# A change to a kernel

A Trainium2 kernel in raw Bass. Each change is traced through the code before it is run; then its result is given, and at the end why.

## The inputs

From the reference program:

~~~python
D_MODEL = 1024
BATCH = 1
SEQ = 1024
DEPTH = 2
RET_HEADS = 4
RET_DK = 128
RET_DV = 256
RET_CHUNK = 128
RET_QK_W = RET_HEADS * RET_DK
RET_V_W = RET_HEADS * RET_DV
DN_HEADS = 8
DN_DK = 128
DN_DV = 128
DN_CHUNK = 64
DN_QK_W = DN_HEADS * DN_DK
DN_V_W = DN_HEADS * DN_DV
CONV_K = 4
CONV_W = 2 * DN_QK_W + DN_V_W
ROPE_BASE = 10000.0
EPS = 1e-6
SPLITS = (RET_QK_W, RET_QK_W, RET_V_W, RET_V_W,
          DN_QK_W, DN_QK_W, DN_V_W, DN_V_W, DN_HEADS, DN_HEADS,
          D_MODEL, D_MODEL)
IN_W = sum(SPLITS)
kernel_name = "hybrid_retention_gated_deltanet_parallel"
_drawn_inputs = setup_inputs
def setup_inputs(seed: int = 0) -> dict:
    key = jax.random.key(seed)
    ks = jax.random.split(key, 12)
    f32 = jnp.float32
    x = jax.random.normal(ks[0], (BATCH, SEQ, D_MODEL), f32)
    norm_gain = 1.0 + 0.02 * jax.random.normal(ks[1], (DEPTH, D_MODEL), f32)
    w_in = jax.random.normal(ks[2], (DEPTH, D_MODEL, IN_W), f32) * D_MODEL ** -0.5
    conv_w = jax.random.normal(ks[3], (DEPTH, CONV_K, CONV_W), f32) * CONV_K ** -0.5
    a_log = jnp.log(jax.random.uniform(ks[4], (DEPTH, DN_HEADS), f32, 1.0, 16.0))
    dt = jnp.exp(jax.random.uniform(ks[5], (DEPTH, DN_HEADS), f32, np.log(1e-3), np.log(1e-1)))
    dt_bias = dt + jnp.log(-jnp.expm1(-dt))
    dn_norm_gain = 1.0 + 0.02 * jax.random.normal(ks[6], (DEPTH, DN_DV), f32)
    w_up_ret = jax.random.normal(ks[7], (DEPTH, RET_V_W, D_MODEL), f32) * RET_V_W ** -0.5
    w_up_dn = jax.random.normal(ks[8], (DEPTH, DN_V_W, D_MODEL), f32) * DN_V_W ** -0.5
    w_out = jax.random.normal(ks[9], (DEPTH, D_MODEL, D_MODEL), f32) * D_MODEL ** -0.5
    final_gain = 1.0 + 0.02 * jax.random.normal(ks[10], (D_MODEL,), f32)
    return {"x": x, "norm_gain": norm_gain, "w_in": w_in, "conv_w": conv_w, "a_log": a_log,
            "dt_bias": dt_bias, "dn_norm_gain": dn_norm_gain, "w_up_ret": w_up_ret,
            "w_up_dn": w_up_dn, "w_out": w_out, "final_gain": final_gain}
def setup_inputs(seed=0):
    import zlib
    import numpy as np
    out = dict(_drawn_inputs(seed))
    spreads = {}
    factors = {'dn_norm_gain': 6.295, 'final_gain': 2.92}
    for name, (base, spread) in spreads.items():
        noise = np.random.default_rng([zlib.crc32(name.encode()), seed]).standard_normal(out[name].shape)
        drawn = base * np.exp(spread * noise) if base else spread * noise
        out[name] = __import__('jax').numpy.asarray(drawn.astype(out[name].dtype))
    for name, factor in factors.items():
        out[name] = (out[name] * factor).astype(out[name].dtype)
    return out
~~~

## The kernel

This version passes the check below. Parts that the changes do not touch are left out, as marked.

~~~python
from contextlib import ExitStack
import numpy as np
import concourse.bass as bass
from concourse import mybir
F32 = mybir.dt.float32
F32R = mybir.dt.float32r
ALU = mybir.AluOpType
ACT = mybir.ActivationFunctionType
P = 128
D_MODEL, SEQ, DEPTH = 1024, 1024, 2
KT = D_MODEL // P
HALF = 512
NHALF = SEQ // HALF
CPH = HALF // P
NCH = SEQ // P
RH, RDV = 4, 256
DH = 8
DK = 128
# ... lines 19 to 24 left out
BASE = 16
NB = P // BASE
LEVELS = [16, 32, 64]
NLV = len(LEVELS)
LVW = P // 2
# ... lines 30 to 36 left out
C_ID, C_UP, C_NT, C_NL, C_BD, C_ONE, C_LV = 0, P, 2 * P, 3 * P, 4 * P, 5 * P, 6 * P
C_E = C_LV + (NLV - 1) * LVW
C_ALL = C_E + BASE
# ... lines 40 to 46 left out
        self.sem, self.per = handle, per
    def after(self, t, k):
        return t * self.per + (self.per + k)
def constants():
# ... lines 51 to 54 left out
    for s in LEVELS[:-1]:
        level = (row // (2 * s) == col // (2 * s)) & (row % (2 * s) < s) & (col % (2 * s) >= s)
        parts.append(level.reshape(P, P // (2 * s), 2, s)[:, :, 1, :].reshape(P, LVW))
    parts.append(row % BASE == col[:, 0:BASE])
    masks = np.concatenate([np.asarray(p, np.float32) for p in parts], 1)
    half = DK // 2
    inv = np.power(np.float32(10000.0), -np.arange(half, dtype=np.float32) / np.float32(half)).astype(np.float32)
# ... lines 62 to 68 left out
        ret[h, :, P:2 * P] = np.exp((col + 1.0) * lg)
        ret[h, :, 2 * P] = np.exp((P - 1 - i) * lg) * DK ** -0.5
        ret[h, :, 2 * P + 1] = np.exp(P * lg)
    return {"masks": masks, "rope": rope.reshape(P, 2 * SEQ), "ret": ret.astype(np.float32)}
# ... lines 73 to 80 stand in the diff
        for c in range(CPH):
            at(3 * c, "ks", c)
            at(3 * c + 1, "xu", c)
# ... lines 84 to 118 stand in the diff
    out, pieces = [], 0
# ... lines 120 to 135 stand in the diff
            if pieces % (2 * KT) == 0:
                waiting.insert(0, ("split", pieces // (2 * KT)))
            out.append(("fill", 1))
            pieces += 1
            if pieces % KT == 0:
                i = pieces // KT - 1
                what, b = blocks[i // 2], i % 2
                out.append(("evac", i // 2, what, b))
                if what in "KQV":
# ... lines 145 to 154 stand in the diff
def build(nc, x, norm_gain, w_in, conv_w, a_log, dt_bias, dn_gain, w_up_ret, w_up_dn, w_out, final_gain,
          masks, rope, ret, out):
    ctx = ExitStack()
    with ctx:
        def sb(name, shape, dt=F32):
            return ctx.enter_context(nc.sbuf_tensor(name, shape, dt))
        def signal(name, per):
            s = Signal(ctx.enter_context(nc.semaphore(name)), per)
            signals.append(s)
# ... lines 164 to 172 left out
        mk = sb("mk", [P, C_ALL])
# ... lines 174 to 182 left out
        def lower(ap, i):
            return ap.rearrange("p (g w s) -> p g w s", w=2, s=LEVELS[i])[:, :, 1, :]
        def bcast4(ap):
            return ap.unsqueeze(1).to_broadcast([P, CPH, P])
        place = {"at": 0}
        def plan(at=0):
            place["at"] = at
        o_all = nc.alloc_sbuf_tensor_at("o_all", [P, KT, SEQ], F32, offset=arena_at + 4 * O_ALL_AT)
        def ar(name, shape, dt=F32):
            n = int(np.prod(shape[1:]))
            a = place["at"]
            place["at"] = a + n
            assert place["at"] <= ARENA, (name, place)
            if dt is F32:
                v = arena[:, a:a + n]
                if len(shape) == 3:
                    v = v.rearrange("p (a b) -> p a b", a=shape[1])
                if len(shape) == 4:
                    v = v.rearrange("p (a b c) -> p a b c", a=shape[1], b=shape[2])
                return v
            return nc.alloc_sbuf_tensor_at(name, shape, dt, offset=arena_at + 4 * a)
# ... lines 204 to 207 left out
        kqv = ar("kqv", [P, 3, SEQ])
        gate_t = ar("gate_t", [P, 2, HALF])
        sq = ar("sq", [P, HALF])
        sz = ar("sz", [P, SEQ])
        osq = sq
# ... lines 213 to 219 stand in the diff
        vv = ar("vv", [P, CPH, LVW])
        xs, xm = vv[:, 0, :].rearrange("p (c i) -> p c i", c=CPH), vv[:, 1, :].rearrange("p (c i) -> p c i", c=CPH)
        uu = ar("uu", [P, P])
        vn = ar("vn", [P, 2, P])
        state = ar("state", [P, 2, P])
        ky = ar("ky", [P, 6, CPH])
        nse, egl, qe = (ar(n, [P, 2, CPH]) for n in ("nse", "egl", "qe"))
# ... lines 227 to 277 left out
        dense_ps = ctx.enter_context(nc.psum_tensor("dense_ps", [P, 2, HALF], F32))
        wk = [ctx.enter_context(nc.psum_tensor(f"work{n}", [P, HALF], F32)) for n in range(6)]
# ... lines 280 to 283 left out
        l_dram = nc.dram_tensor("l_scratch", [NB, CPH, BASE, BASE], F32)
# ... lines 285 to 317 left out
        kqv_ok = signal("kqv_ready", 6)
# ... lines 319 to 322 left out
        hs_ok = signal("head_scalars", 1)
        m_ok, dec_ok = signal("masked_gc", 2), signal("decay_ready", 2)
        egc_ok, egl_ok, qd_ok = signal("exp_gc_ready", 1), signal("exp_gc_last", 1), signal("q_dec_ready", 1)
        gram_ps, kt_ps, qt_ps = signal("gram_psum", 1), signal("k_tokens_psum", 1), signal("q_tokens_psum", 1)
        kq_ps, vt_ps = signal("kq_psum", 1), signal("v_tokens_psum", 1)
        ky_s, ky_p, vs_ok = signal("key_scalars", 6), signal("key_power", 1), signal("v_scale", 1)
        nl_ok, sv_s = signal("neg_l_ready", 1), signal("solve_steps", 2 * BASE - 1)
        l_st, l_in = signal("l_blocks_stored", 16 * NB), signal("l_blocks_loaded", 16)
        x_ps, x_ok = signal("x_psum", NLV), signal("x_ready", NLV)
        v_ps, vv_ok = signal("level_v_psum", NLV), signal("level_v_ready", NLV)
# ... lines 333 to 370 left out
        def _(eng):
# ... lines 372 to 387 left out
            with eng.Fori(0, DEPTH) as lay:
# ... lines 389 to 413 left out
                def row_load(h, b):
                    u = eng.snap(l * (2 * DH) + (2 * h + b))
                    eng.wait_ge(m_ok.sem, m_ok.after(u, 0))
                    settled(eng)
                    eng.wait_ge(egc_ok.sem, egc_ok.after(u, 0))
# ... lines 419 to 431 stand in the diff
                    settled(eng)
                    eng.dma_start(lb, l_dram[:, :, :, :].rearrange("a c i k -> a (c i k)").unsqueeze(1)
# ... lines 434 to 453 stand in the diff
                        load_w(m + BLK_HEADS + 7, w_src(l, w_in, DZ0 + P + h * P))
# ... lines 455 to 465 stand in the diff
                    for j in range(2):
                        load_w(m + 2 + j, w_src(l, w_in, RV0 + j * P + h * RDV))
                    for j in range(2):
                        load_w(m + 4 + j, w_src(l, w_in, RZ0 + j * P + h * RDV))
# ... lines 470 to 501 left out
        def _(eng):
            def turn(bank, blocks):
                for c, src in enumerate(blocks):
                    mm = eng.transpose(wk[bank][:, c * P:(c + 1) * P], src, ident)
                return mm
            def dense_pieces(g, slot, hi, lo, inc=1, ready=None, halves=range(NHALF)):
                for b in halves:
                    seg = slice(b * HALF, (b + 1) * HALF)
                    for k in range(KT):
# ... lines 511 to 521 left out
                        mm = eng.matmul(dense_ps[:, b, :], w_lo[:, slot, k, :], hi[:, k, seg],
# ... lines 523 to 530 left out
            for i in range(NCH):
                eng.wait_ge(xin_in[i % 2], 16 * (i // 2 + 1))
                for a in range(2):
                    if i >= 1:
                        eng.wait_ge(xin_ok, 2 * i - 1 + a)
                    mm = turn(a, [xin[:, i % 2, (4 * a + c) * P:(4 * a + c + 1) * P] for c in range(4)])
                    if a == 1:
                        mm.then_inc(xin_ps, 1)
                    else:
                        mm.then_inc(out_ps, 1)
# ... lines 541 to 545 left out
            with eng.Fori(0, DEPTH) as lay:
# ... lines 547 to 555 left out
                for c in range(NCH):
                    mm = eng.transpose(wk[3][:, 16 * c:16 * c + 16], ba[:, c * P:(c + 1) * P], ident[0:16, 0:16])
                mm.then_inc(b_tokps.sem, 1)
# ... lines 559 to 564 left out
                for c in range(NCH):
                    mm = eng.transpose(wk[c // 4][0:DH, (c % 4) * P:(c % 4 + 1) * P], small[:, 1, :, c], ident)
                mm.then_inc(b_rowps.sem, 1)
                def delta_unit(kind, h):
                    b = 0 if kind in ("even", "even_last") else 1
                    nb = 1 - b
                    g0 = {"first": BLK_FIRST, "even": BLK_HEADS, "odd": BLK_HEADS + 3, "even_last": BLK_RET - 1,
                          "odd_last": BLK_RET + 2}[kind]
                    g = eng.snap(n + h * 6) if kind in ("even", "odd") else n
                    tn = eng.snap(l * (2 * DH) + (2 * h + b + 1))
# ... lines 575 to 580 stand in the diff
                    fills = stream()
                    def ch(j, c):
                        return kqv[:, j, nb * HALF + c * P:nb * HALF + (c + 1) * P]
                    for step in unit_schedule(kind):
                        what = step[0]
# ... lines 586 to 595 stand in the diff
                            turn(4, [ch(0, c) for c in range(CPH)]).then_inc(kt_ps.sem, 1)
                        elif what == "qt":
                            eng.wait_ge(kqv_ok.sem, kqv_ok.after(hn, 3 + nb))
                            if t is not None:
                                eng.wait_ge(ob_ok.sem, ob_ok.after(t, 0))
                            turn(1 + nb, [ch(1, c) for c in range(CPH)]).then_inc(qt_ps.sem, 1)
                        elif what == "kq":
                            eng.wait_ge(kqv_ok.sem, kqv_ok.after(hn, 3 + nb))
                            eng.wait_ge(sq_ok.sem, sq_ok.after(tn, 1))
                            for c in range(CPH):
                                mm = eng.matmul(wk[1 + nb][:, c * P:(c + 1) * P], ch(0, c), ch(1, c), start=True, stop=True)
                            mm.then_inc(kq_ps.sem, 1)
                        elif what == "vt":
                            eng.wait_ge(kqv_ok.sem, kqv_ok.after(hn, 5 + nb))
                            if t is not None:
                                eng.wait_ge(st_ok.sem, st_ok.after(t, CPH))
                            turn(0, [ch(2, c) for c in range(CPH)]).then_inc(vt_ps.sem, 1)
                        elif what == "turn":
                            i = step[1]
                            w = P if i < NLV - 1 else LVW
                            eng.wait_ge(xt_ok.sem, xt_ok.after(tn, i + 1))
                            if i == 0:
                                eng.wait_ge(nl_ok.sem, nl_ok.after(tn, 1))
                            if w < P:
                                settled(eng)
                            for c in range(CPH):
                                mm = eng.transpose(wk[3][0:w, c * w:(c + 1) * w], xT[nb][0:w, c, 0:w], ident[0:w, 0:w])
                            mm.then_inc(x_ps.sem, 1)
                        elif what == "level_v":
                            i = step[1]
                            if i == 0:
                                eng.wait_ge(kd_ok.sem, kd_ok.after(tn, 1))
# ... lines 628 to 637 stand in the diff
                            i = step[1]
                            w = P if i < NLV - 1 else LVW
                            eng.wait_ge(x_ok.sem, x_ok.after(tn, i + 1))
                            eng.wait_ge(vv_ok.sem, vv_ok.after(tn, i + 1))
                            if w < P:
                                settled(eng)
                            for c in range(CPH):
                                mm = eng.matmul(wk[5][0:w, c * LVW:(c + 1) * LVW], xx[0:w, c, 0:w], vv[0:w, c, :],
                                                start=True, stop=True)
                            mm.then_inc(xp_ps.sem, 1)
                        elif what == "ks":
                            c = step[1]
# ... lines 650 to 657 left out
                        elif what == "xu":
# ... lines 659 to 665 left out
                            eng.matmul(wk[0][:, P:2 * P], xT[b][:, c, :], u, start=True, stop=True).then_inc(xu_ps.sem, 1)
                        elif what == "so":
                            c = step[1]
                            first = b == 0 and c == 0
# ... lines 670 to 676 left out
                            dst = wk[1 + b][:, c * P:(c + 1) * P]
# ... lines 678 to 699 left out
                def ret_head(h, last):
# ... lines 701 to 706 left out
                    for hf in range(NHALF):
# ... lines 708 to 711 left out
                        def ch(ap, c):
                            return ap[:, hf * HALF + c * P:hf * HALF + (c + 1) * P]
# ... lines 714 to 720 left out
                        for c in range(CPH):
                            mm = eng.matmul(wk[1][:, c * P:(c + 1) * P], ch(rkq[:, 0, :], c), ch(rkq[:, 1, :], c),
# ... lines 723 to 727 left out
                        for e in range(2):
                            mm = turn(2 + e, [ch(rvT[:, e, :], c) for c in range(CPH)])
# ... lines 730 to 735 left out
                        for c in range(CPH):
# ... lines 737 to 741 left out
                            dst = wk[4 if c < 2 else 1][:, (c % 2) * RDV:(c % 2 + 1) * RDV]
                            eng.matmul(dst, rsc[:, c, :], rvt[:, c, :], start=True, stop=(cc == 0))
                            if cc:
                                eng.wait_ge(rst_ok.sem, rst_ok.after(t, cc))
                                mm = eng.matmul(dst, rqd[:, c, :], rstate[:, cc % 2, :], start=False, stop=True)
# ... lines 747 to 789 left out
        def _(eng):
# ... lines 791 to 803 left out
            with eng.Fori(0, DEPTH) as lay:
# ... lines 805 to 858 left out
                def delta_unit(kind, h):
                    b = 0 if kind in ("even", "even_last") else 1
                    nb = 1 - b
# ... lines 862 to 866 left out
                    hn = eng.snap(l * DH + (h + b))
                    hz = eng.snap(l * DH + h) if kind != "first" else None
                    hc = eng.snap(l * DH + (h + 1))
                    for step in unit_schedule(kind):
                        what = step[0]
                        if what == "evac":
                            blk, of, half = step[1:]
# ... lines 874 to 876 left out
                            elif of == "Z":
                                eng.wait_ge(dense_ok[half].sem, dense_ok[half].after(gg, 1))
                                eng.wait_ge(sz_ok.sem, sz_ok.after(hn, 0))
                                eng.wait_ge(gt_st[half].sem, gt_st[half].after(hc, 0))
                                eng.activation(gate_t[:, half, :], dense_ps[:, half, :], ACT.Tanh, scale=0.5)\
                                   .then_inc(zt_ok.sem, 1)
                            elif of in "DR":
                                a = "DR".index(of)
                                eng.wait_ge(dense_ok[half].sem, dense_ok[half].after(gg, 1))
                                eng.wait_ge(sz_ok.sem, sz_ok.after(hc, 0))
                                eng.wait_ge(gt_st[half].sem, gt_st[half].after(hc, 16 * a))
                                eng.activation(gate_t[:, half, :], dense_ps[:, half, :], ACT.Tanh, scale=0.5)\
                                   .then_inc(gt_ok.sem, 1)
                                eng.wait_ge(gt_ok.sem, gt_ok.after(hc, 2 * a + half + 1))
                                eng.sem_inc(dense_free[half].sem, 1)
                                eng.dma_start(gate_dram[a, bass.ds(h + 1, 1), :, half * HALF:(half + 1) * HALF]
                                              .rearrange("k p t -> p (k t)"), gate_t[:, half, :])\
                                   .then_inc(gt_st[half].sem, 16)
                            elif of in ("rk", "rq"):
                                ret_swap(l * RH, gg, ("rk", "rq").index(of), half)
                            else:
                                ret_v(l * RH, gg, int(of[2]), half)
                        elif what == "tanh":
                            i = step[1]
                            eng.wait_ge(conv_s.sem, conv_s.after(hc, 4 * (i + 1)))
                            eng.wait_ge(kqv_ok.sem, kqv_ok.after(hc, i - 1))
                            eng.activation(th[:, i % 2, :], acc[:, i % 2, :], ACT.Tanh, scale=0.5).then_inc(th_ok.sem, 1)
                        elif what == "dec":
                            w, wb = tn + step[1], (nb + step[1]) % 2
# ... lines 906 to 912 stand in the diff
                            for c in range(CPH):
                                ins = eng.activation(dect[:, c, :], dect[:, c, :], ACT.Exp,
                                                     bias=hs[:, 4, CPH * wb + c:CPH * wb + c + 1])
                            ins.then_inc(dec_ok.sem, 1)
                            eng.wait_ge(row_in.sem, row_in.after(w, 16))
                            eng.wait_ge(qd_ok.sem, qd_ok.after(w, 0))
                            eng.activation(egcb.rearrange("p c t -> p (c t)"), gcb, ACT.Exp).then_inc(egc_ok.sem, 1)
# ... lines 920 to 922 left out
                            eng.activation(egl[:, wb, :], egcb[:, :, P - 1], ACT.Copy).then_inc(egl_ok.sem, 1)
                        elif what == "kc":
                            eng.wait_ge(kqv_ok.sem, kqv_ok.after(hn, 1 + nb))
                            if t is not None:
                                eng.wait_ge(ks_ps[nb].sem, ks_ps[nb].after(hz, 0 if nb else CPH - 1))
                            eng.activation(kc[nb], kqv[:, 0, nb * HALF:(nb + 1) * HALF].rearrange("p (c t) -> p c t", c=CPH),
                                           ACT.Copy).then_inc(kc_ok.sem, 1)
                        elif what == "qt":
# ... lines 931 to 933 left out
                            eng.activation(sq, wk[1 + nb][:, :], ACT.Square).then_inc(sq_ok.sem, 1)
                        elif what == "turn":
# ... lines 936 to 939 left out
                            eng.activation(xx[0:w, :, 0:w], wk[3][0:w, 0:CPH * w].rearrange("p (c t) -> p c t", c=CPH),
                                           ACT.Copy).then_inc(x_ok.sem, 1)
# ... lines 942 to 951 left out
                        elif what == "store":
                            seg = slice(b * HALF, (b + 1) * HALF)
# ... lines 954 to 1054 left out
        def _(eng):
# ... lines 1056 to 1110 left out
            with eng.Fori(0, DEPTH) as lay:
# ... lines 1112 to 1151 left out
                def head_scalars(t, h):
                    eng.tensor_copy(hs, small[:, :, bass.ds(h, 1), :].rearrange("p a h c -> p a (h c)"))\
                       .then_inc(hs_ok.sem, 1)
                def ret_rope(t, j, b):
                    i = 2 * j + b
                    seg = slice(b * HALF, (b + 1) * HALF)
# ... lines 1158 to 1167 left out
                def delta_unit(kind, h):
                    b = 0 if kind in ("even", "even_last") else 1
                    nb = 1 - b
# ... lines 1171 to 1175 left out
                    hn = eng.snap(l * DH + (h + b))
                    hz = eng.snap(l * DH + h) if kind != "first" else None
                    hc = eng.snap(l * DH + (h + 1))
                    ns_of = slice(CPH * nb, CPH * nb + CPH)
                    def conv(i, k):
                        src = raw[:, (i // 2) % 2, k + i % 2 * HALF:k + (i % 2 + 1) * HALF]
                        wcol = cols[:, bass.ds(ROW_CONV + 24 * k + 8 * (1, 0, 2)[i // 2] + (h + 1), 1)]
                        if k == 0:
                            eng.wait_ge(raw_ok.sem, raw_ok.after(hc, i + 1))
                            eng.wait_ge(kqv_ok.sem, kqv_ok.after(hc, i - 1))
                            eng.tensor_scalar(acc[:, i % 2, :], src, wcol, None, ALU.mult).then_inc(conv_s.sem, 1)
                        else:
                            eng.wait_ge(conv_s.sem, conv_s.after(hc, 4 * i + k))
                            eng.scalar_tensor_tensor(out=acc[:, i % 2, :], in0=src, scalar=wcol, in1=acc[:, i % 2, :],
                                                     op0=ALU.mult, op1=ALU.add).then_inc(conv_s.sem, 1)
                    def silu(i):
                        old = l * (2 * DH) + (2 * h + i % 2)
                        eng.wait_ge(th_ok.sem, th_ok.after(hc, i + 1))
# ... lines 1194 to 1201 left out
                        eng.scalar_tensor_tensor(out=kqv[:, i // 2, i % 2 * HALF:(i % 2 + 1) * HALF], in0=th[:, i % 2, :],
                                                 scalar=1.0, in1=acc[:, i % 2, :], op0=ALU.add, op1=ALU.mult)\
                           .then_inc(kqv_ok.sem, 1)
                    for step in unit_schedule(kind):
# ... lines 1206 to 1209 left out
                        elif what == "conv":
                            conv(step[1], step[2])
                        elif what == "silu":
                            silu(step[1])
                        elif what == "z_silu":
                            half = step[1]
                            eng.wait_ge(zt_ok.sem, zt_ok.after(hn, half + 1))
                            eng.wait_ge(o_st[half].sem, o_st[half].after(hn, 0))
                            eng.scalar_tensor_tensor(out=sz[:, half * HALF:(half + 1) * HALF], in0=gate_t[:, half, :],
                                                     scalar=1.0, in1=dense_ps[:, half, :], op0=ALU.add, op1=ALU.mult)\
                               .then_inc(sz_ok.sem, 1)
                            eng.wait_ge(sz_ok.sem, sz_ok.after(hn, half + 1))
                            eng.sem_inc(dense_free[half].sem, 1)
                        elif what == "rope":
                            ret_rope(l * RH, step[1], step[2])
                        elif what == "head_scalars":
# ... lines 1226 to 1254 stand in the diff
                            eng.wait_ge(kt_ps.sem, kt_ps.after(tn, 1))
                            if t is not None:
                                eng.wait_ge(st_ps.sem, st_ps.after(t, 0))
                            eng.tensor_tensor(kd[nb], chunks(4), per_token(hs[:, 3, ns_of]), ALU.mult).then_inc(kd_ok.sem, 1)
                        elif what == "vs":
                            eng.wait_ge(ky_p.sem, ky_p.after(tn, 1))
                            eng.scalar_tensor_tensor(out=ky[:, 5, :], in0=ky[:, 4, :], scalar=0.5, in1=hs[:, 0, ns_of],
                                                     op0=ALU.mult, op1=ALU.mult).then_inc(vs_ok.sem, 1)
                        elif what == "qe":
# ... lines 1264 to 1267 left out
                            eng.tensor_scalar(qe[:, nb, :], qss, 4.0 * EPS * DK, 16.0 * EPS * EPS * DK, ALU.mult, ALU.add)\
                               .then_inc(qe_s.sem, 1)
                        elif what == "kq":
                            eng.wait_ge(kq_ps.sem, kq_ps.after(tn, 1))
                            eng.wait_ge(dec_ok.sem, dec_ok.after(tn, 2))
                            if t is not None:
                                eng.wait_ge(o_ps.sem, o_ps.after(t, 0))
                            eng.tensor_tensor(aT[nb], chunks(1 + nb), dect, ALU.mult).then_inc(aT_ok.sem, 1)
                        elif what == "vt":
                            eng.wait_ge(vt_ps.sem, vt_ps.after(tn, 1))
                            eng.wait_ge(vs_ok.sem, vs_ok.after(tn, 1))
                            eng.tensor_tensor(vb[nb], chunks(0), per_token(ky[:, 5, :]), ALU.mult).then_inc(vb_ok.sem, 1)
                        elif what == "level_v":
                            i = step[1]
                            eng.wait_ge(v_ps.sem, v_ps.after(tn, i + 1))
# ... lines 1283 to 1349 left out
                        elif what == "ob":
                            seg = slice(b * HALF, (b + 1) * HALF)
# ... lines 1352 to 1363 left out
                def ret_head(h, last):
# ... lines 1365 to 1374 left out
                    for hf in range(NHALF):
# ... lines 1376 to 1413 left out
                        for c in range(CPH):
                            o_src = wk[4 if c < 2 else 1][:, (c % 2) * RDV:(c % 2 + 1) * RDV]
                            ins = eng.tensor_scalar(ron[:, c, :], o_src, bmv[:, c, 0:1], brs[:, 1, c:c + 1],
# ... lines 1417 to 1457 left out
                for j in range(KT):
                    split_w(n + BLK_UPR + j + 1, (BLK_UPR + j + 1) % 2)
                    for b in range(NHALF):
                        seg = slice(b * HALF, (b + 1) * HALF)
# ... lines 1462 to 1483 left out
        def _(eng):
# ... lines 1485 to 1490 left out
            with eng.Fori(0, DEPTH) as lay:
# ... lines 1492 to 1494 left out
                for k in range(0, KT, 2):
                    eng.wait_ge(n_hi.sem, n_hi.after(l, k + 1))
                    eng.tensor_tensor(act_lo[:, k, :], hfull[:, k % HBUF, :], act_hi[:, k, :].bitcast(F32),
                                      ALU.subtract).then_inc(n_lo[0].sem, 1)
                split_w(n + BLK_K0, BLK_K0 % 2)
                split_w(n + BLK_FIRST, BLK_FIRST % 2)
                def delta_unit(kind, h):
                    b = 0 if kind in ("even", "even_last") else 1
                    nb = 1 - b
                    g0 = {"first": BLK_FIRST, "even": BLK_HEADS, "odd": BLK_HEADS + 3, "even_last": BLK_RET - 1,
                          "odd_last": BLK_RET + 2}[kind]
                    g = eng.snap(n + h * 6) if kind in ("even", "odd") else n
                    tn = eng.snap(l * (2 * DH) + (2 * h + b + 1))
                    t = eng.snap(l * (2 * DH) + (2 * h + b)) if kind != "first" else None
                    hn = eng.snap(l * DH + (h + b))
                    hz = eng.snap(l * DH + h) if kind != "first" else None
                    gcb3 = gcb.rearrange("p (c t) -> p c t", c=CPH)
                    for step in unit_schedule(kind):
                        what = step[0]
                        if what == "split":
                            idx = g0 + step[1] + 1
                            split_w(g + idx, idx % 2)
# ... lines 1517 to 1529 stand in the diff
                            eng.wait_ge(egc_ok.sem, egc_ok.after(tn, 1))
                            if t is not None:
                                eng.wait_ge(o_ps.sem, o_ps.after(t, 0))
                            eng.tensor_tensor(qd[nb], kqv[:, 1, nb * HALF:(nb + 1) * HALF]
# ... lines 1534 to 1537 left out
                delta_unit("first", -1)
                with eng.Fori(0, DH - 1) as h:
                    delta_unit("even", h)
# ... lines 1541 to 1543 left out
                def ret_head(h, last):
# ... lines 1545 to 1547 left out
                    for hf in range(NHALF):
                        if last and hf == 1:
                            for k in range(KT):
                                eng.wait_ge(od_hi.sem, od_hi.after(l, k + 1))
                                eng.tensor_tensor(act_lo[:, k, 0:HALF], stage[:, k % 4, :],
                                                  act_hi[:, k, 0:HALF].bitcast(F32), ALU.subtract).then_inc(od_lo_p.sem, 1)
# ... lines 1554 to 1564 left out
                for k in range(0, KT, 2):
                    eng.wait_ge(od_hi.sem, od_hi.after(l, KT + k + 1))
                    eng.tensor_tensor(act_lo[:, k, HALF:SEQ], stage[:, k % 4, :], act_hi[:, k, HALF:SEQ].bitcast(F32),
                                      ALU.subtract).then_inc(od_lo_p.sem, 1)
                for j in range(1, KT):
                    split_w(n + BLK_UPD + j + 1, (BLK_UPD + j + 1) % 2)
                for j in range(KT):
                    split_w(n + BLK_UPR + j + 1, (BLK_UPR + j + 1) % 2)
                    for b in range(NHALF):
                        seg = slice(b * HALF, (b + 1) * HALF)
# ... lines 1575 to 1581 left out
def kernel(**inputs):
# ... lines 1583 to 1588 left out
    for name, a in given.items():
        arrays[f"in_{name}"] = a
        args.append(nc.dram_tensor(f"in_{name}", a.shape, mybir.dt.from_np(a.dtype), kind="ExternalInput").ap())
# ... lines 1592 to 1595 left out
~~~

## The check

Each version is built for the chip and then run in the instruction-level simulator with its race detector on. The run must end, and the outputs must be finite and agree with the reference within bounds. A version can fail by a data race, a semaphore race, a deadlock, NaN or inf, wrong values, a read of memory that it has not written, or a refusal by the build. The simulator fills memory that was never written with NaN and refuses most reads of bytes that still belong to an earlier tile.

## Change 1, to the kernel above

~~~diff
--- before.py
+++ after.py
@@ -73,8 +73,8 @@
 UNIT_BLOCKS = {"first": "QVDR", "even": "KZQ", "odd": "VDR", "even_last": ("Z", "rk", "rq"), "odd_last": ("rv0", "rv1")}
 def unit_schedule(kind):
     blocks = UNIT_BLOCKS[kind]
-    shift = 8 if kind == "first" else 0
-    slots = [[] for _ in range(24 + shift)]
+    shift = 11 if kind == "first" else 0
+    slots = [[] for _ in range(32 if kind == "first" else 24)]
     def at(n, *step):
         slots[n].append(step)
     if kind != "first":
@@ -84,35 +84,38 @@
             at(3 * c + 2, "so", c)
         at(12, "osq")
         at(13, "og")
-        at(15, "on")
-        at(16, "ob")
-        at(18, "store")
+        at(14, "on")
+        at(15, "ob")
+        at(17, "store")
+    def begin(n, d):
+        at(n, "gram", d)
+        at(n + 1, "keys", d)
+        at(n + 2, "nl", d)
+    if kind == "first":
+        at(2, "mask", 0)
+        at(3, "dec", 0)
+        begin(6, 0)
     if kind != "odd_last":
-        at(shift, "gram")
-        at(shift + 1, "keys")
-        at(shift + 2, "nl")
+        at(shift + 1, "kc")
+        at(shift + 2, "kt")
+        at(shift + 2, "vs")
         for k in range(BASE - 1):
-            at(shift + 6 + k // 3, "solve", k)
-        at(shift + 11, "spread")
+            at(shift + 3 + k // 3, "solve", k)
+        at(shift + 4, "qt")
+        at(shift + 5, "qe")
+        at(shift + 7, "kq")
+        at(shift + 8, "spread")
         for n in range(NLV):
-            at(shift + 12 + 3 * n, "turn", n)
-            at(shift + 13 + 3 * n, "level_v", n)
-            at(shift + 14 + 3 * n, "level_x", n)
-        at(shift + 2, "kt")
-        at(shift + 3, "kc")
-        at(shift + 4, "vs")
-        at(shift + 9, "qt")
-        at(shift + 11, "qe")
-        at(shift + 12, "kq")
-        at(shift + 17, "vt")
-    if kind == "first":
-        at(4, "mask", 0)
-        at(5, "dec", 0)
+            at(shift + 9 + 3 * n, "turn", n)
+            at(shift + 10 + 3 * n, "level_v", n)
+            at(shift + 11 + 3 * n, "level_x", n)
+        at(shift + 20, "vt")
+    if kind == "even":
+        at(11, "head_scalars")
     if kind in ("first", "even", "odd"):
-        at(shift + 14, "mask", 1)
-        at(shift + 16, "dec", 1)
-    if kind == "even":
-        at(shift + 13, "head_scalars")
+        at(shift + 12, "mask", 1)
+        at(shift + 14, "dec", 1)
+        begin(shift + 18, 1)
     def taps(i):
         return [("conv", i, k) for k in range(TAPS)] + [("tanh", i)]
     waiting = {"first": taps(0) + taps(1), "odd": taps(3), "odd_last": [("rope", 1, 1)]}.get(kind, [])
@@ -120,16 +123,17 @@
     def spread(n):
         nonlocal waiting
         silus = []
-        while waiting and n > 0:
+        while waiting and (n > 0 or waiting[0][0] in ("split", "z_silu")):
             x = waiting.pop(0)
             out.append(x)
             if x[0] == "tanh":
                 silus.append(("silu", x[1]))
-            else:
+            elif x[0] not in ("split", "z_silu"):
                 n -= 1
         waiting = silus + waiting
     for n, steps in enumerate(slots):
         out.extend(steps)
+        ahead = []
         for _ in range(2):
             if pieces == 2 * KT * len(blocks):
                 break
@@ -145,10 +149,13 @@
                     if not (kind == "even" and what == "Q" and b == 1):
                         waiting += taps(2 * "KQV".index(what) + b)
                 elif what == "Z":
-                    waiting.append(("z_silu", b))
+                    ahead.append(("z_silu", b))
                 elif what in ("rk", "rq") and not (kind == "even_last" and what == "rq" and b == 1):
                     waiting.append(("rope", ("rk", "rq").index(what), b))
-        spread(0 if shift + 6 <= n <= shift + 10 else 1 if shift <= n < shift + 13 else 2)
+        slot = n - shift
+        spread(0 if 3 <= slot < 8 else 1 if 0 <= slot < 18 and slot not in (12, 15) else 2)
+        ready = sum(x[0] == "z_silu" for x in waiting)
+        waiting = waiting[:ready] + ahead + waiting[ready:]
     while waiting:
         spread(1)
     return out
@@ -213,7 +220,9 @@
         gcb = ar("gcb", [P, HALF])
         egcb = ar("egcb", [P, CPH, P])
         hs = ar("hs", [P, 5, NCH])
-        decl, dect, nl, xx, gd = (ar(n, [P, CPH, P]) for n in ("decl", "dect", "nl", "xx", "gd"))
+        dect, xx, gd = (ar(n, [P, CPH, P]) for n in ("dect", "xx", "gd"))
+        decl = [ar(f"decl{i}", [P, CPH, P]) for i in range(2)]
+        nl = decl
         on = gd
         kc, kd, vb, aT, qd, xT = ([ar(n, [P, CPH, P]) for _ in range(2)] for n in ("kc", "kd", "vb", "aT", "qd", "xT"))
         lb = ar("lb", [P, CPH, BASE * BASE])
@@ -419,13 +428,13 @@
                     settled(eng)
                     eng.dma_start(gcb, row_dram[bass.ds(h, 1), b * HALF:(b + 1) * HALF].to_broadcast([P, HALF]))\
                        .then_inc(row_in.sem, 16)
-                def l_blocks(u):
+                def l_blocks(u, half):
                     t = eng.snap(l * (2 * DH) + u)
                     eng.wait_ge(nl_ok.sem, nl_ok.after(t, 1))
                     settled(eng)
                     for a in range(NB):
                         seg = slice(BASE * a, BASE * (a + 1))
-                        eng.dma_start(l_dram[a].rearrange("c i k -> i c k"), nl[seg, :, seg]).then_inc(l_st.sem, 16)
+                        eng.dma_start(l_dram[a].rearrange("c i k -> i c k"), nl[half][seg, :, seg]).then_inc(l_st.sem, 16)
                     eng.wait_ge(l_st.sem, l_st.after(t, 16 * NB))
                     settled(eng)
                     eng.wait_ge(sv_s.sem, sv_s.after(t, 0))
@@ -434,20 +443,20 @@
                                   .to_broadcast([NB, BASE, CPH * BASE * BASE])).then_inc(l_in.sem, 16)
                 row_load(0, 0)
                 load_w(n + BLK_FIRST + 2, w_src(l, w_in, GD0))
+                row_load(0, 1)
+                l_blocks(0, 0)
                 load_w(n + BLK_FIRST + 3, w_src(l, w_in, GR0))
-                l_blocks(0)
-                row_load(0, 1)
                 load_w(n + BLK_HEADS, w_src(l, w_in, DK0 + P))
                 load_w(n + BLK_HEADS + 1, w_src(l, w_in, DZ0))
+                l_blocks(1, 1)
                 def unit_loads(h, more):
                     m = eng.snap(n + h * 6)
                     load_w(m + BLK_HEADS + 2, w_src(l, w_in, DQ0 + P + h * P))
-                    l_blocks(2 * h + 1)
                     row_load(h + 1, 0)
                     load_w(m + BLK_HEADS + 3, w_src(l, w_in, DV0 + P + h * P))
                     load_w(m + BLK_HEADS + 4, w_src(l, w_in, GD0 + P + h * P))
+                    l_blocks(2 * h + 2, 0)
                     load_w(m + BLK_HEADS + 5, w_src(l, w_in, GR0 + P + h * P))
-                    l_blocks(2 * h + 2)
                     row_load(h + 1, 1)
                     if more:
                         load_w(m + BLK_HEADS + 6, w_src(l, w_in, DK0 + 2 * P + h * P))
@@ -455,11 +464,11 @@
                     else:
                         load_w(m + BLK_HEADS + 6, w_src(l, w_in, DZ0 + P + h * P))
                         load_w(m + BLK_HEADS + 7, w_src(l, w_in, RK0))
+                    l_blocks(2 * h + 3, 1)
                 with eng.Fori(0, DH - 2) as h:
                     unit_loads(h, True)
                 unit_loads(DH - 2, False)
                 load_w(n + BLK_RET + 1, w_src(l, w_in, RQ0))
-                l_blocks(2 * DH - 1)
                 def ret_loads(h, more):
                     t = eng.snap(l * RH + h)
                     m = eng.snap(n + h * 6 + BLK_RET)
@@ -575,6 +584,7 @@
                     t = eng.snap(l * (2 * DH) + (2 * h + b)) if kind != "first" else None
                     hn = eng.snap(l * DH + (h + b))
                     hz = eng.snap(l * DH + h) if kind != "first" else None
+                    hc = eng.snap(l * DH + (h + 1))
                     def stream():
                         for j in range(len(UNIT_BLOCKS[kind])):
                             yield from dense_pieces(g + (g0 + j), (g0 + j) % 2, act_hi, act_lo)
@@ -586,10 +596,13 @@
                         if what == "fill":
                             next(fills)
                         elif what == "gram":
-                            eng.wait_ge(kqv_ok.sem, kqv_ok.after(hn, 1 + nb))
-                            eng.wait_ge(x_ok.sem, x_ok.after(tn, 0))
+                            d = step[1]
+                            half = (nb + d) % 2
+                            eng.wait_ge(kqv_ok.sem, kqv_ok.after(hc if d else hn, 1 + half))
+                            eng.wait_ge(x_ok.sem, x_ok.after(tn + d, 0))
                             for c in range(CPH):
-                                mm = eng.matmul(wk[3][:, c * P:(c + 1) * P], ch(0, c), ch(0, c), start=True, stop=True)
+                                k_c = kqv[:, 0, half * HALF + c * P:half * HALF + (c + 1) * P]
+                                mm = eng.matmul(wk[3][:, c * P:(c + 1) * P], k_c, k_c, start=True, stop=True)
                             mm.then_inc(gram_ps.sem, 1)
                         elif what == "kt":
                             eng.wait_ge(vv_ok.sem, vv_ok.after(tn, 0))
@@ -628,10 +641,10 @@
                             for c in range(CPH):
                                 dst = slice(c * LVW, (c + 1) * LVW)
                                 if i < NLV - 1:
-                                    mm = eng.matmul(wk[4][:, dst], nl[:, c, :], lower(xT[nb][:, c, :], i),
+                                    mm = eng.matmul(wk[4][:, dst], nl[nb][:, c, :], lower(xT[nb][:, c, :], i),
                                                     start=True, stop=True)
                                 else:
-                                    mm = eng.matmul(wk[4][0:LVW, dst], nl[LVW:P, c, 0:LVW], xT[nb][LVW:P, c, LVW:P],
+                                    mm = eng.matmul(wk[4][0:LVW, dst], nl[nb][LVW:P, c, 0:LVW], xT[nb][LVW:P, c, LVW:P],
                                                     start=True, stop=True)
                             mm.then_inc(v_ps.sem, 1)
                         elif what == "level_x":
@@ -906,7 +919,7 @@
                             eng.wait_ge(hs_ok.sem, hs_ok.after(hc, 1))
                             eng.wait_ge(m_ok.sem, m_ok.after(w, 1))
                             for c in range(CPH):
-                                ins = eng.activation(decl[:, c, :], decl[:, c, :], ACT.Exp,
+                                ins = eng.activation(decl[wb][:, c, :], decl[wb][:, c, :], ACT.Exp,
                                                      bias=hs[:, 1, CPH * wb + c:CPH * wb + c + 1])
                             ins.then_inc(dec_ok.sem, 1)
                             eng.wait_ge(m_ok.sem, m_ok.after(w, 2))
@@ -1226,29 +1239,33 @@
                             eng.wait_ge(dec_ok.sem, dec_ok.after(tn, 2))
                             head_scalars(hc, h + 1)
                         elif what == "gram":
-                            eng.wait_ge(gram_ps.sem, gram_ps.after(tn, 1))
+                            tw = eng.snap(tn + step[1])
+                            eng.wait_ge(gram_ps.sem, gram_ps.after(tw, 1))
                             eng.tensor_tensor(gd, chunks(3), bcast4(ident), ALU.mult).then_inc(ky_s.sem, 1)
-                            eng.wait_ge(ky_s.sem, ky_s.after(tn, 1))
+                            eng.wait_ge(ky_s.sem, ky_s.after(tw, 1))
                             eng.tensor_reduce(ky[:, 0, :], gd, mybir.AxisListType.X, ALU.add).then_inc(ky_s.sem, 1)
                         elif what == "keys":
-                            eng.wait_ge(ky_s.sem, ky_s.after(tn, 2))
+                            tw = eng.snap(tn + step[1])
+                            half = (nb + step[1]) % 2
+                            mine = slice(CPH * half, CPH * half + CPH)
+                            eng.wait_ge(ky_s.sem, ky_s.after(tw, 2))
                             eng.tensor_scalar(ky[:, 1, :], ky[:, 0, :], 0.25, EPS, ALU.mult, ALU.add).then_inc(ky_s.sem, 1)
-                            eng.wait_ge(ky_s.sem, ky_s.after(tn, 3))
+                            eng.wait_ge(ky_s.sem, ky_s.after(tw, 3))
                             eng.reciprocal(ky[:, 2, :], ky[:, 1, :]).then_inc(ky_s.sem, 1)
-                            eng.wait_ge(ky_s.sem, ky_s.after(tn, 4))
-                            eng.wait_ge(hs_ok.sem, hs_ok.after(hn, 1))
-                            eng.scalar_tensor_tensor(out=ky[:, 3, :], in0=ky[:, 2, :], scalar=-0.25, in1=hs[:, 0, ns_of],
+                            eng.wait_ge(ky_s.sem, ky_s.after(tw, 4))
+                            eng.wait_ge(hs_ok.sem, hs_ok.after(hc if step[1] else hn, 1))
+                            eng.scalar_tensor_tensor(out=ky[:, 3, :], in0=ky[:, 2, :], scalar=-0.25, in1=hs[:, 0, mine],
                                                      op0=ALU.mult, op1=ALU.mult).then_inc(ky_s.sem, 1)
-                            eng.scalar_tensor_tensor(out=nse[:, nb, :], in0=ky[:, 2, :], scalar=-0.25, in1=hs[:, 2, ns_of],
+                            eng.scalar_tensor_tensor(out=nse[:, half, :], in0=ky[:, 2, :], scalar=-0.25, in1=hs[:, 2, mine],
                                                      op0=ALU.mult, op1=ALU.mult).then_inc(ky_s.sem, 1)
                         elif what == "nl":
-                            eng.wait_ge(ky_s.sem, ky_s.after(tn, 6))
-                            eng.wait_ge(dec_ok.sem, dec_ok.after(tn, 1))
-                            eng.wait_ge(v_ps.sem, v_ps.after(tn, 0))
-                            eng.wait_ge(l_st.sem, l_st.after(tn, 0))
+                            tw = eng.snap(tn + step[1])
+                            own = nl[(nb + step[1]) % 2]
+                            eng.wait_ge(ky_s.sem, ky_s.after(tw, 6))
+                            eng.wait_ge(dec_ok.sem, dec_ok.after(tw, 1))
                             for c in range(CPH):
-                                ins = eng.scalar_tensor_tensor(out=nl[:, c, :], in0=wk[3][:, c * P:(c + 1) * P],
-                                                               scalar=ky[:, 3, c:c + 1], in1=decl[:, c, :],
+                                ins = eng.scalar_tensor_tensor(out=own[:, c, :], in0=wk[3][:, c * P:(c + 1) * P],
+                                                               scalar=ky[:, 3, c:c + 1], in1=own[:, c, :],
                                                                op0=ALU.mult, op1=ALU.mult)
                             ins.then_inc(nl_ok.sem, 1)
                         elif what == "kt":
@@ -1517,13 +1534,14 @@
                         elif what == "mask":
                             w = tn + step[1]
                             eng.wait_ge(row_in.sem, row_in.after(w, 16))
-                            eng.wait_ge(nl_ok.sem, nl_ok.after(w, 0))
-                            eng.tensor_tensor(decl, bcast4(mk[:, C_NL:C_NL + P]), gcb3, ALU.subtract).then_inc(m_ok.sem, 1)
+                            eng.wait_ge(v_ps.sem, v_ps.after(w - 1 if step[1] else w, 0))
+                            eng.tensor_tensor(decl[(nb + step[1]) % 2], bcast4(mk[:, C_NL:C_NL + P]), gcb3, ALU.subtract).then_inc(m_ok.sem, 1)
                             eng.wait_ge(aT_ok.sem, aT_ok.after(w, 0))
                             eng.tensor_tensor(dect, gcb3, bcast4(mk[:, C_NT:C_NT + P]), ALU.add).then_inc(m_ok.sem, 1)
                         elif what == "keys":
-                            eng.wait_ge(ky_s.sem, ky_s.after(tn, 3))
-                            eng.wait_ge(vs_ok.sem, vs_ok.after(tn, 0))
+                            tw = eng.snap(tn + step[1])
+                            eng.wait_ge(ky_s.sem, ky_s.after(tw, 6))
+                            eng.wait_ge(vs_ok.sem, vs_ok.after(tw, 0))
                             eng.tensor_tensor(ky[:, 4, :], ky[:, 1, :], negh[:, 0:CPH], ALU.pow).then_inc(ky_p.sem, 1)
                         elif what == "qt":
                             eng.wait_ge(kqv_ok.sem, kqv_ok.after(hn, 3 + nb))
~~~

### Trace

1. The hunks, in diff order.
   - `unit_schedule`: "first" keeps its 32 slots and its shift grows to 11. `gram`/`keys`/`nl` take an offset d and run one unit ahead at `shift + 18`. `kt`, `kc`, `qt`, `kq`, `solve`, `turn` and `vt` change slots, and so do `mask`, `dec`, `head_scalars`, `on`, `ob` and `store`.
   - `spread`: `split` and `z_silu` cost nothing, and `z_silu` goes to the front one slot later.
   - Arena: `decl` and `nl` become one pair, `decl[0..1]`.
   - DMA queue: `l_blocks(u, half)` and `row_load` are reordered.
   - PE: `gram` reads the chosen half of K into `wk[3]`, and `level_v` reads `nl[nb]`.
   - ACT: `dec` works on `decl[wb]`.
   - Vector: `gram`/`keys`/`nl` use `tw`, and the `v_ps` and `l_st` waits leave `nl`.
   - GpSimd: `mask` waits on `v_ps` instead of `nl_ok`, and `keys` waits for 6.

2. Arena space. Before: `decl, dect, nl, xx, gd`, five tiles of 4×128 fp32. Now: three tiles plus two. The total is unchanged. The order within the group changes. Retention overlays, if any, stand in omitted lines and cannot be judged.

3. Does each unit get exactly one gram, keys and nl?
   - "first" (tn=0) does `begin(6, 0)` for unit 0 and `begin(29, 1)` for unit 1.
   - "even" h has tn=2h+1 and begins 2h+2. "odd" h has tn=2h+2 and begins 2h+3.
   - The last odd, h=6, begins 15, which "even_last" (tn=15) consumes. "odd_last" begins nothing.
   - That makes 16 per layer, so `gram_ps`, `ky_s` and `nl_ok` keep their counts.

4. Heads and halves.
   - first: nb=0, d=1, half 1, `hc`=0, which is unit 1.
   - even h: nb=1, d=1, half 0, head h+1, which is unit 2h+2.
   - odd h: nb=0, d=1, half 1, head h+1, which is unit 2h+3.
   - `kqv_ok.after(hc if d else hn, 1 + half)` names the right silu each time.

5. Does that silu precede the gram on the vector queue, or do PE and vector stall each other?
   - first, `spread(2)` while slot < 0: conv 0 takes slots 0 and 1, tanh(0) slot 2, silu(0) slot 3, silu(1) slot 5. Gram 0 is at 6 and gram 1 at 29.
   - even: K half 0 is evacuated at slot 3 and spread is 0 through slot 7. Convs fall at 8–11, tanh(0) at 12 and silu(0) at 13, before gram at 18.
   - odd needs silu(1), already emitted in even at slot 16.
   - `vt` in odd at 20 needs count 5. The initial taps(3) use slots 0–2 and 8–10; taps(4) end with silu(4) at 14. In first, silu(4) is at 21 and `vt` at 31. Each producer is emitted earlier.

6. `decl[half]` is rewritten by `mask` for w while unit w-2 used the same buffer. Does anything order its readers?
   - PE: `v_ps.after(w - 1 if step[1] else w, 0)` demands all level products of units up to w-2. For step 0 it demands every earlier unit.
   - DMA stores: the queue holds `eng.wait_ge(l_st.sem, l_st.after(t, 16 * NB))` before the reload. The reload's `l_in` must feed the solve, then `xt_ok`, then `turn`, then `v_ps`. The solve's own wait is omitted. Given it, the removed `l_st` wait is covered.
   - Vector's write as nl: `turn` 0 has `nl_ok.after(tn, 1)` ahead of the PE products.
   - `nl` itself follows `dec_ok.after(tw, 1)`, which follows `m_ok`, so it inherits the `v_ps` wait.

7. Bank 3. Gram d=1 overwrites the bank that `turn` used at 9, 12 and 15. `x_ok.after(tn + d, 0)` requires all three ACT copies of unit tn. The next unit's first turn waits on `nl_ok.after(tn, 1)`, after both vector reads of that bank. No collision follows from the printed lines.

8. `gd` is also `on`. Gram at 18 writes it after `on` at 14 and `ob` at 15. Vector's `ob`, whose body is omitted, consumes the transposed result by its place in the schedule, so PE's read should be complete. The next `on` at 14 follows the reduction of gram's product.

9. `ky` is single.
   - GpSimd reads `ky[:, 1]` after `ky_s.after(tw, 6)`. Vector's next rewrite comes after `vs`, which waits `ky_p.after(tn, 1)`; `vs` is at slot 2 and the rewrite at 19.
   - GpSimd's write of `ky[:, 4]` waits `vs_ok.after(tw, 0)`, so the previous reader is done.
   - `nse[:, half]` is rewritten at 19, while the tail of that parity runs at 0–11. Its reader is in an omitted part, but its slots lie earlier.

10. `hs` moves to the next head at even slot 11. Unit 2h+1 uses it in `kd` and `vs` at slot 2 on the same queue, followed there by the convs' waits on vector's own `conv_s` counts, and ACT's use is covered by `dec_ok.after(tn, 2)`. `dec` 1 at 14 and `keys` 1 at 19 then want head h+1: `hs_ok.after(hc, 1)`. Consistent.

11. The DMA queue is blocking. Is there a circular wait?
   - Start: `load_w(first+2)` needs only the split of first+1, emitted in slot 0; block first+0 finishes at slot 8. `row_load(0, 1)` needs mask 0 and `dec` 0 (slots 2 and 3). `l_blocks(0, 0)` needs nl at slot 8; the solve starts at 14.
   - `mask` 1 at 23 has its row long before.
   - `l_blocks(1, 1)` follows the load of HEADS+1, free once the split of HEADS, emitted in slot 24, is done; nl 1 is at 31, and the solve is in even slot 3.
   - Loop: `row_load(h + 1, 0)` follows HEADS+2, free after even slot 8, and is needed at 12. `l_blocks(2 * h + 2, 0)` follows HEADS+4, free after even slot 16, and is needed at odd slot 3. `row_load(h + 1, 1)` follows HEADS+5, free after odd slot 8, and is needed at 12.
   - h=6 issues `l_blocks(15, 1)`, so dropping the old `l_blocks(2 * DH - 1)` loses nothing.

12. `l_dram` is shared by all units. Could stores for w+1 overwrite it during the load for w? nl of w+1 sits at slot 20, after unit w's solve at 3–7, which consumes that load. A GpSimd solve would also be ordered, through mask, dec and nl.

13. `z_silu` and `dense_free`. Z half 0 is evacuated at even slot 11 and z_silu runs at 12; half 1 goes 15 to 16. The Q block wants the halves at 16 and 20. `ob` at 15 needs `sz` half 0, written at 12. In even_last the evacuations are at 3 and 7, and the zero-cost rule lets z_silu through a `spread(0)` slot.

14. `dect` and `egcb`: mask waits `aT_ok.after(w, 0)`, with `kq` at 7 against mask at 12. `dec` waits `qd_ok.after(w, 0)`, with GpSimd's `qt` at 4 against 14. The new operands keep their engines and memories: GpSimd touches only SBUF, and vector's nl has one PSUM tensor input.

15. Weighing. No printed line gives a fault. The riskiest access is the early rewrite of `decl[half]`, closed by the `v_ps.after(w - 1 ...)` wait. Residual doubt is the reordered arena against omitted retention overlays, and omitted waits around `sq` and `egl`. The forecast is that it passes.

Verdict before the run: it passes the check (chance of passing: 77 in 100).

### Result

The version passed the check.

## Why change 1 passed

A near version deadlocked:

~~~text
DeadlockException: Deadlock detected!
simulate(): machine quiescent with 18 timeline(s) still parked — deadlock:
  Core 0: DVE waits for an instruction of its own.
  The program has branches, so an instruction said to be still to come may never run.
  Core 0: DVE is stuck at I-8380 (EventSemaphore, just before kernel.py:1230): z_silu_ready (Sem146) is 17 and must be >= 18. DVE I-7602 (TensorScalarPtr, kernel.py:1230) adds 1 on each pass of its loop, and DVE is stuck in that loop at I-8380; 3 more instructions would add to it.
  Core 0: PE is stuck at I-2497 (Matmult, kernel.py:526): dense_free0 (Sem121) is 50 and must be >= 51. DVE I-7604 (EventSemaphore, 
~~~

From that version to this one:

~~~diff
--- before.py
+++ after.py
@@ -124,5 +124,5 @@
         nonlocal waiting
         silus = []
-        while waiting and n > 0:
+        while waiting and (n > 0 or waiting[0][0] in ("split", "z_silu")):
             x = waiting.pop(0)
             out.append(x)
@@ -155,5 +155,6 @@
         slot = n - shift
         spread(0 if 3 <= slot < 8 else 1 if 0 <= slot < 18 and slot not in (12, 15) else 2)
-        waiting = ahead + waiting
+        ready = sum(x[0] == "z_silu" for x in waiting)
+        waiting = waiting[:ready] + ahead + waiting[ready:]
     while waiting:
         spread(1)
~~~

The easiest place to break was the order of the two `z_silu` steps in "even_last". Its first block is Z, at two pieces a slot, so the halves are evacuated in slots 3 and 7. Slots 3 to 7 get `spread(0)`.

In the near version nothing leaves `waiting` at n = 0, and `waiting = ahead + waiting` puts half 1 in front of half 0, so half 1 is issued first. It adds 1, then waits for its own count, `sz_ok.after(hn, half + 1)`, whose missing increment belongs to half 0, later on the same queue. That is the message: `z_silu_ready` 17, needs 18, DVE waiting for an instruction of its own. With 2 per head (inferred, `per` is not printed), 2 + 7 × 2 + 1 = 17, and head 7 needs 7 × 2 + 4 = 18. PE then waits on `dense_free0`, 50 against 51, likely for half 0 of `rk`.

Here `n > 0 or waiting[0][0] in ("split", "z_silu")` lets half 0 out in slot 4, before half 1 is queued, and `waiting[:ready] + ahead` keeps the order if one were still queued. The earlier kernel's `waiting.append(("z_silu", b))` kept it first in, first out. In "even" the halves go at 12 and 16, in order in both versions. The rule comes from the code; the message confirms it.

On a chip. No chip run of this version is shown, and a pass in the simulator leaves that open.

The trace in hindsight. The forecast was right. Step 13 decided it: it found the evacuations at 3 and 7 and the free pass through `spread(0)`. It did not ask in which order the halves are issued, which is what failed in the near version, and step 15 put the greatest risk at `decl` instead. False: step 11, "block first+0 finishes at slot 8"; 16 pieces at two a slot end in slot 7, and "free after even slot 8" and "free after odd slot 8" are too late as well: each load waits only for the split of the block before it, which stands in slot 0 of that unit. The conclusion stands. Step 1 is also wrong to list `kt` among the steps that change slots: it stays at `shift + 2`, so it moves only in "first", where `shift` grows; `vs`, which does move, is not listed. Steps 6, 8, 9, 11, 12 and 13 lean on omitted bodies or waits (solve, `ob`, `load_w`, the reader of `nse`). The result settles, for the simulator only, the doubts over the arena overlays, `sq`, `egl` and the removed `l_st` wait.

To carry over. When a schedule generator reorders steps that each wait for their own cumulative count, list the emitted order for every unit kind, above all where zero-budget slots let two such steps queue up together.
